# A change to a kernel

A Trainium2 kernel in Tile. Each change is traced through the code before it is run; then its result is given, and at the end why.

## The inputs

From the reference program:

~~~python
D_MODEL = 2048
BATCH = 1
SEQ = 256
DEPTH = 2
D_MIX = D_MODEL
D_SSM = D_MIX // 2
D_ATTN = D_MIX - D_SSM
SSM_GROUP = 16
N_SSM_GROUPS = D_SSM // SSM_GROUP
SSM_STATE = 64
ATTN_HEAD_DIM = 64
ATTN_V_DIM = 2 * ATTN_HEAD_DIM
N_ATTN_HEADS = D_ATTN // ATTN_V_DIM
QK_WIDTH = N_ATTN_HEADS * 2 * ATTN_HEAD_DIM
ROT_DIM = ATTN_HEAD_DIM // 4
ROPE_THETA = 500000.0
Q_BLOCK = 128
DT_MIN = 0.001
DT_MAX = 0.1
LN_EPS = 1e-5
RMS_EPS = 1e-5
DEEPNORM_ALPHA = (2.0 * DEPTH) ** 0.25
DEEPNORM_BETA = (8.0 * DEPTH) ** -0.25
PROJ_SIZES = (D_SSM, D_SSM, QK_WIDTH, QK_WIDTH, D_ATTN, D_ATTN)
D_IN_PROJ = sum(PROJ_SIZES)
PROJ_SPLITS = tuple(int(s) for s in np.cumsum(PROJ_SIZES)[:-1])
kernel_name = "hymba_s5_diffattn_deepnorm_encoder"
~~~

The reference program's inputs, by name, type and shape:

~~~text
x: float32 [1, 256, 2048]
ln_emb_g: float32 [2048]
ln_emb_b: float32 [2048]
w_in: float32 [2, 2048, 6144]
ssm_lam_re: float32 [2, 2, 64, 64]
ssm_lam_im: float32 [2, 2, 64, 64]
ssm_log_step: float32 [2, 2, 64]
ssm_b_re: float32 [2, 2, 64, 64, 16]
ssm_b_im: float32 [2, 2, 64, 64, 16]
ssm_c_re: float32 [2, 2, 64, 16, 64]
ssm_c_im: float32 [2, 2, 64, 16, 64]
ssm_d: float32 [2, 1024]
w_glu: float32 [2, 1024, 1024]
b_glu: float32 [2, 1024]
lambda_q1: float32 [2, 64]
lambda_k1: float32 [2, 64]
lambda_q2: float32 [2, 64]
lambda_k2: float32 [2, 64]
attn_norm_g: float32 [2, 128]
w_out: float32 [2, 2048, 2048]
ln_g: float32 [2, 2048]
ln_b: float32 [2, 2048]
~~~

## The kernel

This version passes the check below.

~~~python
import math
from contextlib import ExitStack
import concourse.bass as bass
import concourse.tile as tile
from concourse import mybir
from concourse._compat import with_exitstack
F32 = mybir.dt.float32
F32R = mybir.dt.float32r
AF = mybir.ActivationFunctionType
ALU = mybir.AluOpType
AX = mybir.AxisListType
D = 2048
S = 256
DEPTH = 2
G = 64
NK = 64
NH = 8
KT = 4
EPS = 1e-5
ALPHA = (2.0 * DEPTH) ** 0.25
TWO_PI = 2.0 * math.pi
MAGIC = 12582912.0
CW1 = 6.28125
CW2 = 1.9350051879882812e-3
CW3 = 3.0199159819567529e-7
C_ID, C_SEL, C_EYE, C_MF, C_MB, C_COS, C_SIN, C_HP, C_W = 0, 128, 192, 208, 209, 210, 466, 722, 723
RAW_BUFS = 4
SPLIT_AHEAD = 2
BUDGET = 1.45
@with_exitstack
def kernel_body(
    ctx: ExitStack,
    tc: tile.TileContext,
    x: bass.AP,
    ln_emb_g: bass.AP,
    ln_emb_b: bass.AP,
    w_in: bass.AP,
    ssm_lam_re: bass.AP,
    ssm_lam_im: bass.AP,
    ssm_log_step: bass.AP,
    ssm_b_re: bass.AP,
    ssm_b_im: bass.AP,
    ssm_c_re: bass.AP,
    ssm_c_im: bass.AP,
    ssm_d: bass.AP,
    w_glu: bass.AP,
    b_glu: bass.AP,
    lambda_q1: bass.AP,
    lambda_k1: bass.AP,
    lambda_q2: bass.AP,
    lambda_k2: bass.AP,
    attn_norm_g: bass.AP,
    w_out: bass.AP,
    ln_g: bass.AP,
    ln_b: bass.AP,
    consts: bass.AP,
    out: bass.AP,
):
    nc = tc.nc
    V, A, PE, GP, SY = nc.vector, nc.scalar, nc.tensor, nc.gpsimd, nc.sync
    mult, add, sub = ALU.mult, ALU.add, ALU.subtract
    sb = ctx.enter_context(tc.tile_pool(name="sb", bufs=1))
    pp = ctx.enter_context(tc.tile_pool(name="pp", bufs=1, space=bass.MemoryType.PSUM))
    def T(shape, tag, bufs=1, dt=F32):
        return sb.tile(shape, dt, tag=tag, name=tag, bufs=bufs)
    def PS(shape, tag, bufs):
        return pp.tile(shape, F32, tag=tag, name=tag, bufs=bufs)
    def tp_bank(shape):
        return PS(shape, "tp", 2)
    def ss_bank(shape):
        return PS(shape, "ss", 2)
    cst = T([128, C_W], "cst")
    SY.dma_start(cst, consts)
    ident = cst[:, C_ID:C_ID + 128]
    sel = cst[:, C_SEL:C_SEL + 64]
    eye = cst[:, C_EYE:C_EYE + 16]
    maskf = cst[:, C_MF:C_MF + 1]
    maskb = cst[:, C_MB:C_MB + 1]
    cos = cst[:, C_COS:C_COS + 256]
    sin = cst[:, C_SIN:C_SIN + 256]
    halfpi = cst[:, C_HP:C_HP + 1]
    mhalf = T([128, 2], "mhalf")
    GP.memset(mhalf, -0.5)
    xv = x[0].rearrange("(k j) d -> j k d", j=4)
    ov = out[0].rearrange("(k j) d -> j k d", j=4)
    xres = tc.dram_tile([S, D], F32, name="xres")
    rpart = tc.dram_tile([S, D], F32, name="rpart")
    u_dr = tc.dram_tile([1024, S], F32, name="u_dr")
    y_dr = tc.dram_tile([1024, S], F32, name="y_dr")
    tab_dr = tc.dram_tile([128, 5, 256], F32, name="tab_dr")
    tabs = {}
    jobs = []
    for l in range(DEPTH):
        for s in range(4):
            jobs += [(l, "in", 0, s), (l, "in", 1, s)]
        order = [2, 3]
        for hp in range(4):
            order += [8 + hp, 12 + hp, 16 + hp]
        order += list(range(20, 24)) + list(range(4, 8))
        for cb in order:
            jobs += [(l, "in", cb, s) for s in range(4)]
        for cb in range(8):
            jobs += [(l, "out", cb, 2), (l, "out", cb, 3)]
        for cb in range(4):
            jobs += [(l, "glu", cb, 0), (l, "glu", cb, 1)]
        for cb in range(8):
            jobs += [(l, "out", cb, 0), (l, "out", cb, 1)]
    raws, split = {}, {}
    def load(i):
        if i >= len(jobs):
            return
        l, kind, cb, s = jobs[i]
        src = {"in": w_in, "glu": w_glu, "out": w_out}[kind][l]
        raw = T([128, KT, 256], "raw", RAW_BUFS)
        SY.dma_start(
            raw,
            src[s * KT * 128:(s + 1) * KT * 128, cb * 256:(cb + 1) * 256].rearrange("(k p) c -> p k c", p=128),
        )
        raws[i] = raw
    def do_split(i):
        if i >= len(jobs):
            return
        raw = raws.pop(i)
        wh = T([128, KT, 256], "wh", SPLIT_AHEAD + 1, F32R)
        wl = T([128, KT, 256], "wl", SPLIT_AHEAD + 1, F32R)
        A.copy(wh, raw)
        V.tensor_tensor(wl, raw, wh.bitcast(F32), sub)
        split[i] = (wh, wl)
    def mm3(o, lh, ll, rh, rl, first, last):
        PE.matmul(o, lhsT=lh, rhs=rh, start=first, stop=False, skip_group_check=True)
        PE.matmul(o, lhsT=lh, rhs=rl, start=False, stop=False, skip_group_check=True)
        PE.matmul(o, lhsT=ll, rhs=rh, start=False, stop=last, skip_group_check=True)
    class Pair:
        def __init__(self):
            self.h = [T([128, 8, 256], f"xh{i}", 1, F32R) for i in range(1)]
            self.l = [T([128, 8, 256], f"xl{i}", 1, F32R) for i in range(1)]
        def more(self):
            self.h.append(T([128, 8, 256], "xh1", 1, F32R))
            self.l.append(T([128, 8, 256], "xl1", 1, F32R))
        def hi(self, kt):
            return self.h[kt // 8][:, kt % 8]
        def lo(self, kt):
            return self.l[kt // 8][:, kt % 8]
    def ln_tiles():
        h = T([128, 16 * 65 * 8], "H")
        r = h[:, 0:4096].rearrange("p (i d) -> p i d", i=2)
        return r, h[:, 4096:6144], h[:, 6144:8192]
    def load_gb(gt, bt, gsrc, bsrc):
        SY.dma_start(gt, gsrc.unsqueeze(0).to_broadcast([128, D]))
        SY.dma_start(bt, bsrc.unsqueeze(0).to_broadcast([128, D]))
    def ln_stats(r, i, c, st):
        V.bn_stats(st[:, i, c, :], r[:, i, c * 512:(c + 1) * 512])
    def ln_finish(r, gt, bt, st, dst):
        ms, rs = [], []
        for i in range(2):
            mv = T([128, 2], "mv", 2)
            V.bn_aggr(mv, st[:, i].rearrange("p c s -> p (c s)"))
            rstd = T([128, 1], "rstd", 2)
            GP.tensor_scalar(rstd, mv[:, 1:2], EPS, None, add)
            GP.tensor_tensor(rstd, rstd, mhalf[:, 0:1], ALU.pow)
            ms.append(mv)
            rs.append(rstd)
        X = None
        if dst is None:
            X = Pair()
            X.more()
        for c in range(4):
            cs = slice(c * 512, (c + 1) * 512)
            for i in range(2):
                V.scalar_tensor_tensor(r[:, i, cs], r[:, i, cs], ms[i][:, 0:1], gt[:, cs], sub, mult)
                V.scalar_tensor_tensor(r[:, i, cs], r[:, i, cs], rs[i], bt[:, cs], mult, add)
            if dst is None:
                SY.dma_start(xres[:, cs].rearrange("(i p) d -> p i d", p=128), r[:, :, cs])
                for k2 in range(2):
                    t = tp_bank([128, 2, 256])
                    for k in range(2):
                        kt = c * 4 + k2 * 2 + k
                        for i in range(2):
                            PE.transpose(t[:, k, i * 128:(i + 1) * 128], r[:, i, kt * 128:(kt + 1) * 128], ident)
                    kt = c * 4 + k2 * 2
                    h, lo_ = X.h[kt // 8][:, kt % 8:kt % 8 + 2], X.l[kt // 8][:, kt % 8:kt % 8 + 2]
                    A.copy(h, t)
                    V.tensor_tensor(lo_, t, h.bitcast(F32), sub)
            else:
                for j in range(4):
                    SY.dma_start(dst[j][:, cs], r[64 * (j % 2):64 * (j % 2) + 64, j // 2, cs])
        return X
    def ssm_tables():
        W = T([128, 14, 128], "a8", 3)
        tab = T([128, 16, 128], "a8", 3)
        lr, li, zr, zi, n, t0, sn, cn, ar, ai, nr, cr, ci, t1 = [W[:, i, :] for i in range(14)]
        ls = T([128, 2], "p_ls")
        for l in range(2):
            ps = slice(64 * l, 64 * l + 64)
            SY.dma_start(lr[ps].rearrange("g (d p) -> g d p", d=2), ssm_lam_re[l].rearrange("d g p -> g d p"))
            SY.dma_start(li[ps].rearrange("g (d p) -> g d p", d=2), ssm_lam_im[l].rearrange("d g p -> g d p"))
            for d in range(2):
                SY.dma_start(ls[ps, d:d + 1], ssm_log_step[l, d].unsqueeze(1))
        step = T([128, 2], "p_st")
        A.activation(step, ls, AF.Exp)
        for d in range(2):
            dsl = slice(64 * d, 64 * d + 64)
            V.tensor_scalar(zr[:, dsl], lr[:, dsl], step[:, d:d + 1], None, mult)
            V.tensor_scalar(zi[:, dsl], li[:, dsl], step[:, d:d + 1], None, mult)
        mag = t1
        A.activation(mag, zr, AF.Exp)
        V.tensor_scalar(n, zi, 1.0 / TWO_PI, MAGIC, mult, add)
        V.tensor_scalar(n, n, MAGIC, None, sub)
        for cw in (CW1, CW2, CW3):
            V.scalar_tensor_tensor(zi, n, -cw, zi, mult, add)
        V.tensor_scalar(zi, zi, 3.1415925, -3.1415925, ALU.min, ALU.max)
        A.activation(sn, zi, AF.Sin)
        A.activation(t0, zi, AF.Abs)
        A.activation(cn, t0, AF.Sin, bias=halfpi, scale=-1.0)
        V.tensor_tensor(ar, mag, cn, mult)
        V.tensor_tensor(ai, mag, sn, mult)
        V.tensor_scalar(nr, ar, 1.0, None, sub)
        den = zr
        V.tensor_tensor(den, lr, lr, mult)
        V.tensor_tensor(t0, li, li, mult)
        V.tensor_tensor(den, den, t0, add)
        V.tensor_tensor(cr, nr, lr, mult)
        V.tensor_tensor(t0, ai, li, mult)
        V.tensor_tensor(cr, cr, t0, add)
        V.tensor_tensor(ci, ai, lr, mult)
        V.tensor_tensor(t0, nr, li, mult)
        V.tensor_tensor(ci, ci, t0, sub)
        V.reciprocal(den, den)
        V.tensor_tensor(tab[:, 0, :], cr, den, mult)
        V.tensor_tensor(tab[:, 4, :], ci, den, mult)
        def cmul(dr, di, pr, pi, qr, qi):
            V.tensor_tensor(dr, pr, qr, mult)
            V.tensor_tensor(t0, pi, qi, mult)
            V.tensor_tensor(dr, dr, t0, sub)
            V.tensor_tensor(di, pr, qi, mult)
            V.tensor_tensor(t0, pi, qr, mult)
            V.tensor_tensor(di, di, t0, add)
        for m in range(1, 4):
            cmul(tab[:, m, :], tab[:, 4 + m, :], tab[:, m - 1, :], tab[:, 3 + m, :], ar, ai)
        V.tensor_copy(tab[:, 8, :], ar)
        V.tensor_copy(tab[:, 12, :], ai)
        for m in range(1, 4):
            cmul(tab[:, 8 + m, :], tab[:, 12 + m, :], tab[:, 7 + m, :], tab[:, 11 + m, :], ar, ai)
        for l in range(2):
            tt = T([128, 5, 256], "tab" if l == 0 else "kx")
            tv = tt[:, 0:4, :].rearrange("p t (g j) -> p t g j", j=4)
            lv = tt[:, 4, :].rearrange("p (v o r g) -> p v o r g", v=2, o=16, r=2)
            ls_ = slice(64 * l, 64 * l + 64)
            for q in range(4):
                t = tp_bank([128, 4, 64])
                for j in range(4):
                    PE.transpose(t[:, j, :], tab[ls_, 4 * q + j, :], ident[ls_, ls_])
                for half in range(2):
                    hs = slice(64 * half, 64 * half + 64)
                    src = t[hs].rearrange("p j g -> p g j")
                    if (half == 0) == (q < 2):
                        src = src[:, :, ::-1]
                    A.copy(tv[hs, q], src)
                if q >= 2:
                    src = t[:, 3, :].rearrange("p (o g) -> p o g", g=4)
                    A.copy(lv[:, q - 2, :, 0, :], src)
                    A.mul(lv[:, q - 2, :, 1, :], src, 1.0 if q == 2 else -1.0)
            if l == 0:
                tabs[0] = tt
            else:
                SY.dma_start(tab_dr, tt)
    cz = [T([128, 2, 8, 32], f"cz{i}") for i in range(2)]
    lt = [T([128, 8, 4, 16], f"lt{i}") for i in range(1)]
    for t in cz + lt:
        GP.memset(t, 0.0)
    class Ssm:
        pass
    ssm = {}
    def ssm_load(l):
        z = ssm[l] = Ssm()
        z.ublocks = 0
        if l == 0:
            z.tab = tabs[0]
        else:
            z.tab = T([128, 5, 256], "tab")
            SY.dma_start(z.tab, tab_dr)
        nat = T([128, 2, 1024], "a8", 3)
        for ri, src in enumerate((ssm_b_re, ssm_b_im)):
            SY.dma_start(nat[64 * ri:64 * ri + 64], src[l].rearrange("d g p c -> g d (p c)"))
        cn = T([128, 2, 8, 128], "a8", 3)
        for ri, src in enumerate((ssm_c_re, ssm_c_im)):
            for d in range(2):
                SY.dma_start(
                    cn[:, ri, :, 64 * d:64 * d + 64],
                    src[l, d].rearrange("(o g) c p -> (g c) o p", o=8),
                )
        z.dd = T([128, 16], "dd")
        GP.memset(z.dd, 0.0)
        for gi in range(4):
            SY.dma_start(
                z.dd[32 * gi:32 * gi + 16, :],
                ssm_d[l].rearrange("(q g c) -> g c q", g=4, c=16)[gi],
            )
        yield 0.0, 2
        z.B = T([128, 2, 64, 16], "bh")
        z.C = T([128, 2, 64, 16], "c8")
        natv = nat.rearrange("q d (p c) -> q (d p) c", c=16)
        Bv = z.B.rearrange("p r g c -> p (r g) c")
        for q in range(4):
            t = tp_bank([128, 4, 128])
            for c in range(4):
                PE.transpose(t[:, c, :], natv[:, :, 4 * q + c], ident)
            A.copy(Bv[:, :, 4 * q:4 * q + 4], t.rearrange("p c g -> p g c"))
            yield 0.0, 1
        Cv = z.C.rearrange("p r (o g) c -> p r o (g c)", o=8)
        for ri in range(2):
            for q in range(2):
                t = tp_bank([128, 4, 128])
                for o in range(4):
                    PE.transpose(t[:, o, :], cn[:, ri, 4 * q + o, :], ident)
                A.mul(Cv[:, ri, 4 * q:4 * q + 4, :], t, 1.0 if ri == 0 else -1.0)
                yield 0.0, 1
    def part(w, z, o, tr, M, m0, m1, op, r):
        gs = slice(8 * o, 8 * o + 8)
        x2 = T([128, 8, 4, 16], "x2")
        for dst, a, m in ((x2, tr + 1, m1), (w[:, r], tr, m0)):
            t = z.tab[:, a, 32 * o:32 * o + 32].rearrange("p (g j) -> p g j", j=4)
            V.tensor_tensor(dst, t.unsqueeze(3).to_broadcast([128, 8, 4, 16]),
                            M[:, m, gs, :].unsqueeze(2).to_broadcast([128, 8, 4, 16]), mult)
        V.tensor_tensor(w[:, r], w[:, r], x2, op)
    def ssm_in(l):
        z = ssm[l]
        z.H = T([128, 16 * 65 * 8], "H").rearrange("p (q k r g) -> p q k r g", q=16, r=2, g=4)
        z.kx = T([128, 16, 7, 16], "kx")
        z.U = T([128, 32, 64], "a8", 3)
        ws = {}
        def wt(o, ri):
            return z.H[:, 2 * o + ri, 0:64].rearrange("p k r g -> p (k r g)").rearrange("p (a b) -> p a b", a=4)
        def trans(o, ri):
            t = tp_bank([128, 4, 128])
            for pr in range(4):
                PE.transpose(t[:, pr, :], ws[o][:, ri, 2 * pr:2 * pr + 2].rearrange("p g j c -> p (g j c)"), ident)
            A.copy(wt(o, ri), t)
        def kernels(o):
            w, c_ = ws[o], cz[o % 2]
            k_ps = tp_bank([128, 2, 64])
            for g in range(8):
                for ri in range(2):
                    gi = g % 4
                    PE.matmul(k_ps[32 * gi:32 * gi + 32, g // 4, :], lhsT=c_[:, ri, g, :],
                              rhs=w[:, ri, g].rearrange("p j c -> p (j c)"),
                              start=ri == 0, stop=ri == 1, tile_position=(0, 32 * gi))
            kx = z.kx[:, 2 * o:2 * o + 2].rearrange("p q m c -> p q (m c)")
            A.activation(kx[:, :, 0:64], k_ps, AF.Copy, scale=maskf)
            A.activation(kx[:, :, 64:112], k_ps[:, :, 16:64], AF.Copy, scale=maskb)
            V.scalar_tensor_tensor(kx[:, :, 48:64], k_ps[:, :, 0:16], maskb, kx[:, :, 48:64], mult, add)
        def states(o):
            ps = []
            for g2 in range(2):
                rows = slice(64 * g2, 64 * g2 + 64)
                s_ = ss_bank([128, 2, 4, 64])
                ps.append(s_)
                for ri in range(2):
                    w = wt(o, ri)
                    for pr in range(4):
                        u = z.U[rows, 4 * o + pr, :]
                        for d in range(2):
                            ds = slice(64 * d, 64 * d + 64)
                            PE.matmul(s_[ds, ri, pr, :], lhsT=w[rows, pr, ds],
                                      rhs=u if d == 0 else u[:, ::-1], start=True, stop=True)
            for g2 in range(2):
                for q in range(2):
                    A.copy(z.H[:, 2 * o + q, 1:65, :, g2::2].rearrange("p k r g -> p r g k"),
                           ps[g2][:, :, 2 * q:2 * q + 2, :])
        done = 0
        for o in range(10):
            if o < 8:
                w = ws[o] = T([128, 2, 8, 4, 16], "w4", 2)
                part(w, z, o, 0, z.B, 0, 1, sub, 0)
                gs = slice(8 * o, 8 * o + 8)
                GP.tensor_copy(cz[o % 2][0:64, :, :, 0:16], z.C[0:64, :, gs, :])
                GP.tensor_copy(cz[o % 2][64:128, :, :, 16:32], z.C[64:128, :, gs, :])
            if 0 < o <= 8:
                trans(o - 1, 1)
                kernels(o - 1)
            yield 1.8, 1
            if o < 8:
                part(ws[o], z, o, 0, z.B, 1, 0, add, 1)
                trans(o, 0)
            while done < o and done < 2 * z.ublocks:
                states(done)
                done += 1
                yield 1.8 if done == 1 else 0.3, 1
            if o == 8:
                kd = z.kx[:, :, 3, :]
                t = T([128, 16, 16], "x2")
                V.tensor_tensor(t, eye.unsqueeze(1).to_broadcast([128, 16, 16]),
                                z.dd.unsqueeze(2).to_broadcast([128, 16, 16]), mult)
                V.tensor_tensor(kd, kd, t, add)
            yield 1.8, 1
        while done < 8:
            if done < 2 * z.ublocks:
                states(done)
                done += 1
            yield 0.1, 1
        GP.memset(z.H[:, :, 0], 0.0)
    def ssm_scan(l):
        z = ssm[l]
        lam = z.tab[:, 4, :].rearrange("p (v q e) -> p v q e", v=2, q=16)
        for s in range(1, 64):
            h = z.H[:, :, s].rearrange("p q r g -> p q (r g)")
            nx = z.H[:, :, s + 1]
            a = T([128, 2, 16, 2, 4], "sa", 2)
            V.tensor_tensor(a.rearrange("p v q r g -> p v q (r g)"), lam,
                            h.unsqueeze(1).to_broadcast([128, 2, 16, 8]), mult)
            V.tensor_tensor(a[:, 0], a[:, 0], nx, add)
            V.tensor_tensor(nx, a[:, 0], a[:, 1, :, ::-1, :], add)
            yield 0.72, 0
    def ssm_out(l):
        z = ssm[l]
        y4s = {}
        hcs = T([128, 2, 2, 2, 4, 64], "bh")
        z.yT = z.yh = None
        selv = sel.rearrange("p (a b c) -> p a b c", a=2, b=2)
        ws = {}
        lps = {}
        def toep(o):
            lp = tp_bank([128, 2, 4, 2, 16])
            for q in range(2):
                kx = z.kx[:, 2 * o + q].rearrange("p m c -> p (m c)")
                for j in range(4):
                    for g2 in range(2):
                        PE.matmul(lp[64 * g2:64 * g2 + 64, q, j], lhsT=kx[:, 16 * (3 - j):16 * (3 - j) + 64],
                                  rhs=selv[:, :, g2, :], start=True, stop=True)
            for q in range(2):
                for g2 in range(2):
                    rows = slice(64 * g2, 64 * g2 + 64)
                    A.copy(lt[0][rows, 4 * q + g2:4 * q + 4:2], lp[rows, q].rearrange("p j g c -> p g j c"))
        def outputs(o):
            yp = ss_bank([128, 4, 64])
            w, hc = ws[o], hcs[:, o % 2]
            for g in range(8):
                dst = yp[64 * (g % 2):64 * (g % 2) + 64, g // 2, :]
                for ri in range(2):
                    PE.matmul(dst, lhsT=w[:, ri, g].rearrange("p j c -> p (j c)"),
                              rhs=hc[:, g // 4, ri, g % 4, :], start=ri == 0, stop=False)
                PE.matmul(dst, lhsT=lt[0][:, g].rearrange("p j c -> p (j c)"),
                          rhs=z.U[:, 4 * o + g // 2, :], start=False, stop=True)
            if o % 2 == 0:
                y4s[o // 2] = T([128, 8, 64], "ub", 2)
            A.copy(y4s[o // 2][:, 4 * (o % 2):4 * (o % 2) + 4, :], yp)
        yv = y_dr.rearrange("(q g c) (j k) -> g j c q k", g=2, c=16, j=4)
        def ready(n):
            for g2 in range(2):
                for j in range(4):
                    SY.dma_start(yv[g2, j][:, 8 * n:8 * n + 8], y4s[n][64 * g2 + 16 * j:64 * g2 + 16 * j + 16])
        def load_y():
            z.yT = T([128, 8, 256], "a8", 3)
            for n in range(2):
                SY.dma_start(z.yT[:, 4 * n:4 * n + 4],
                             y_dr[512 * n:512 * n + 512].rearrange("(o p) t -> p o t", p=128))
        def split_y():
            z.yh = T([128, 8, 256], "bh", 1, F32R)
            z.yl = T([128, 8, 256], "c8", 1, F32R)
            for c in range(4):
                cs = slice(2 * c, 2 * c + 2)
                A.activation(z.yT[:, cs], z.yT[:, cs], AF.Gelu_apprx_tanh)
            for c in range(4):
                cs = slice(2 * c, 2 * c + 2)
                A.copy(z.yh[:, cs], z.yT[:, cs])
                V.tensor_tensor(z.yl[:, cs], z.yT[:, cs], z.yh[:, cs].bitcast(F32), sub)
        for o in range(9):
            if o < 8:
                w = ws[o] = T([128, 2, 8, 4, 16], "w4", 2)
                part(w, z, o, 2, z.C, 0, 1, add, 0)
                for q in range(2):
                    hc = hcs[:, o % 2, q]
                    src = z.H[:, 2 * o + q, 0:64]
                    A.copy(hc[0:64], src[0:64].rearrange("p k r g -> p r g k"))
                    A.copy(hc[64:128], src[64:128, ::-1].rearrange("p k r g -> p r g k"))
            if o > 0:
                outputs(o - 1)
                if o % 2 == 0:
                    ready(o // 2 - 1)
            yield 1.8, 1
            if o < 8:
                part(ws[o], z, o, 2, z.C, 1, 0, sub, 1)
                toep(o)
                yield 1.8, 1
        load_y()
        yield 0.0, 2
        split_y()
        yield 2.0, 0
    swap = list(range(8, 16)) + list(range(0, 8)) + list(range(16, 32))
    def lam_of(l):
        t = T([128, 4, 64], "lv", 1)
        for i, src in enumerate((lambda_q1, lambda_k1, lambda_q2, lambda_k2)):
            SY.dma_start(t[:, i, :], src[l:l + 1, :].to_broadcast([128, 64]))
        tv = t.rearrange("p (m k) d -> p m k d", m=2)
        V.tensor_tensor(tv[:, :, 0, :], tv[:, :, 0, :], tv[:, :, 1, :], mult)
        s2 = T([128, 2], "ls2", 2)
        V.tensor_reduce(s2, tv[:, :, 0, :], AX.X, add)
        e2 = T([128, 2], "le2", 2)
        A.activation(e2, s2, AF.Exp)
        neg = T([128, 1], "nlam", 2)
        init = 0.8 - 0.6 * math.exp(-0.3 * l)
        V.scalar_tensor_tensor(neg, e2[:, 1:2], -init, e2[:, 0:1], add, sub)
        gs = T([128, 1], "gsc", 2)
        SY.dma_start(gs, attn_norm_g[l].unsqueeze(1))
        V.tensor_scalar(gs, gs, 1.0 - init, None, mult)
        return neg, gs
    def rotary(ps, tag, scale, store):
        qs = T([128, 2, 256], "qs")
        A.activation(qs, ps, AF.Copy, scale=scale)
        yield 0.0, 1
        sh = T([128, 2, 256], "sh")
        qr = store[tag] = T([128, 2, 256], tag)
        cb = cos.unsqueeze(1).to_broadcast([128, 2, 256])
        sb_ = sin.unsqueeze(1).to_broadcast([128, 2, 256])
        V.stream_shuffle(sh, qs, swap)
        V.tensor_tensor(qr, qs, cb, mult)
        yield 1.2, 1
        V.tensor_tensor(sh, sh, sb_, mult)
        V.tensor_tensor(qr, qr, sh, add)
        yield 1.2, 0
    def head(hp, h, store, v, oT, neg, gsc):
        if h:
            yield 0.0, 3
        qr, kr = store["qr"], store["kr"]
        sc = PS([128, 2, 2, 256], "sc", 1)
        for m in range(2):
            rows = slice(64 * m, 64 * m + 64)
            for i in range(2):
                PE.matmul(sc[:, m, i, :], lhsT=qr[rows, h, i * 128:(i + 1) * 128], rhs=kr[rows, h, :],
                          start=True, stop=True)
        yield 0.0, 1
        mx = T([128, 4], "mx", 2)
        V.tensor_reduce(mx, sc.rearrange("p m i k -> p (m i) k"), AX.X, ALU.max, negate=True)
        e = T([128, 2, 2, 256], "e4")
        sm = T([128, 4], "sm", 2)
        for m in range(2):
            for i in range(2):
                c = 2 * m + i
                A.activation(e[:, m, i, :], sc[:, m, i, :], AF.Exp, bias=mx[:, c:c + 1], accum_out=sm[:, c:c + 1])
        yield 1.2, 1
        rc = T([128, 4], "rc", 2)
        V.reciprocal(rc, sm)
        V.scalar_tensor_tensor(rc[:, 2:4], sm[:, 0:2], neg, rc[:, 2:4], mult, mult)
        for i in range(2):
            V.scalar_tensor_tensor(e[:, 0, i, :], e[:, 1, i, :], rc[:, 2 + i:3 + i], e[:, 0, i, :], mult, add)
        yield 0.9, 1
        tw = tp_bank([128, 2, 256])
        for i in range(2):
            for k in range(2):
                PE.transpose(tw[:, k, i * 128:(i + 1) * 128], e[:, 0, i, k * 128:(k + 1) * 128], ident)
        wT = T([128, 2, 256], "wT")
        A.copy(wT, tw)
        yield 0.0, 1
        o = ss_bank([128, 2, 128])
        for i in range(2):
            for k in range(2):
                PE.matmul(o[:, i, :], lhsT=wT[:, k, i * 128:(i + 1) * 128], rhs=v[:, k, h * 128:(h + 1) * 128],
                          start=k == 0, stop=k == 1)
        ms = T([128, 2], "ms", 2)
        sq = T([128, 2, 128], "sq")
        for i in range(2):
            A.activation(sq[:, i, :], o[:, i, :], AF.Square, scale=rc[:, i:i + 1], accum_out=ms[:, i:i + 1])
        GP.tensor_scalar(ms, ms, 1.0 / 128.0, EPS, mult, add)
        GP.tensor_tensor(ms, ms, mhalf, ALU.pow)
        GP.tensor_tensor(ms, ms, rc[:, 0:2], mult)
        on = T([128, 2, 128], "on")
        for i in range(2):
            A.activation(on[:, i, :], o[:, i, :], AF.Copy, scale=ms[:, i:i + 1])
        yield 0.0, 1
        t = tp_bank([128, 256])
        for i in range(2):
            PE.transpose(t[:, i * 128:(i + 1) * 128], on[:, i, :], ident)
        A.activation(oT[:, 2 * hp + h, :], t, AF.Copy, scale=gsc)
        yield 0.0, 0
    lanes = []
    clock = [0, 0.0]
    class Lane:
        def __init__(self, gen, prio, after=None):
            self.gen, self.prio, self.at, self.done, self.after = gen, prio, 0, False, after
            lanes.append(self)
            lanes.sort(key=lambda a: a.prio)
        def one(self):
            try:
                cost, gap = next(self.gen)
            except StopIteration:
                self.done = True
                lanes.remove(self)
                return 0.0
            self.at = clock[0] + gap
            return cost
        def ready(self):
            return self.at <= clock[0] and (self.after is None or self.after.done)
    def side(budget):
        clock[0] += 1
        clock[1] = min(clock[1] + budget, budget)
        moved = True
        while moved and clock[1] > 0:
            moved = False
            for a in list(lanes):
                if clock[1] > 0 and a.ready() and not a.done:
                    clock[1] -= a.one()
                    moved = True
                    break
    def finish(lane):
        while not lane.done:
            if lane.after is not None:
                finish(lane.after)
            lane.one()
    r, gt, bt = ln_tiles()
    for j in range(4):
        SY.dma_start(r[64 * (j % 2):64 * (j % 2) + 64, j // 2, :], xv[j])
    load_gb(gt, bt, ln_emb_g, ln_emb_b)
    for i in range(RAW_BUFS):
        load(i)
    st = T([128, 2, 4, 6], "st")
    for i in range(2):
        for c in range(4):
            ln_stats(r, i, c, st)
    for i in range(SPLIT_AHEAD):
        do_split(i)
        load(RAW_BUFS + i)
    X = ln_finish(r, gt, bt, st, None)
    ssm_tables()
    ji = 0
    def step(fn, budget=BUDGET):
        nonlocal ji
        do_split(ji + SPLIT_AHEAD)
        load(ji + SPLIT_AHEAD + RAW_BUFS)
        wh, wl = split.pop(ji)
        fn(wh, wl)
        ji += 1
        side(budget)
    def acc_bank():
        return PS([128, 2, 256], "acc", 2)
    def sub_step(acc, s, hi, lo, k0, k1, tok_major=False, budget=BUDGET):
        def fn(wh, wl):
            for m in range(2):
                ms = slice(m * 128, (m + 1) * 128)
                for k in range(KT):
                    kt = s * KT + k
                    first, last = m == 0 and kt == k0, kt == k1
                    if tok_major:
                        mm3(acc[:, m, :], hi(kt)[:, ms], lo(kt)[:, ms], wh[:, k, :], wl[:, k, :], first, last)
                    else:
                        mm3(acc[:, m, :], wh[:, k, ms], wl[:, k, ms], hi(kt), lo(kt), first, last)
        step(fn, budget)
    def block(hi, lo, n=4, tok_major=False):
        acc = acc_bank()
        for s in range(n):
            sub_step(acc, s, hi, lo, 0, n * KT - 1, tok_major)
        return acc
    l_load = Lane(ssm_load(0), 1)
    for l in range(DEPTH):
        finish(l_load)
        z = ssm[l]
        l_in = Lane(ssm_in(l), 3)
        uview = u_dr.rearrange("(q g c) (j k) -> g j c q k", g=2, c=16, j=4)
        l_in.one()
        def u_done(b, acc):
            ub = T([128, 2, 256], "ub", 2)
            A.copy(ub, acc)
            SY.dma_start(u_dr[256 * b:256 * b + 256].rearrange("(o p) t -> p o t", p=128), ub)
            for g2 in range(2):
                for j in range(4):
                    SY.dma_start(z.U[64 * g2 + 16 * j:64 * g2 + 16 * j + 16, 8 * b:8 * b + 8],
                                 uview[g2, j][:, 8 * b:8 * b + 8])
            z.ublocks = b + 1
        hi, lo = X.hi, X.lo
        acc2 = [acc_bank(), acc_bank()]
        for s in range(4):
            for b in range(2):
                sub_step(acc2[b], s, hi, lo, 0, 15)
                if s == 3:
                    u_done(b, acc2[b])
        for b in (2, 3):
            u_done(b, block(hi, lo))
        neg, gsc = lam_of(l)
        l_scan = Lane(ssm_scan(l), 5, after=l_in)
        oT = T([128, 8, 256], "a8", 3)
        store = {}
        heads = []
        for hp in range(4):
            acc = block(hi, lo)
            for a in heads:
                finish(a)
            rq = Lane(rotary(acc, "qr", 0.125, store), 0)
            rq.one()
            acc = block(hi, lo)
            finish(rq)
            rk = Lane(rotary(acc, "kr", 1.0, store), 0)
            rk.one()
            acc = block(hi, lo, tok_major=True)
            v = T([128, 2, 256], "v", 2)
            A.copy(v, acc)
            finish(rk)
            if hp == 0:
                l_out = Lane(ssm_out(l), 4, after=l_scan)
            heads = [Lane(head(hp, h, store, v, oT, neg, gsc), 1 + 0.1 * h) for h in range(2)]
        for b in range(4):
            acc = block(hi, lo)
            if b == 3:
                for a in heads:
                    finish(a)
            sg = T([128, 2, 256], "qs" if b == 3 else "sh")
            A.activation(sg, acc, AF.Silu)
            V.tensor_tensor(oT[:, 2 * b:2 * b + 2, :], oT[:, 2 * b:2 * b + 2, :], sg, mult)
        sgs = T([128, 8, 256], "a8", 3)
        for b in range(4):
            acc = block(hi, lo)
            A.activation(sgs[:, 2 * b:2 * b + 2, :], acc, AF.Silu)
        M = Pair()
        for c in range(4):
            cs = slice(2 * c, 2 * c + 2)
            A.copy(M.h[0][:, cs], oT[:, cs])
            V.tensor_tensor(M.l[0][:, cs], oT[:, cs], M.h[0][:, cs].bitcast(F32), sub)
        for cb in range(8):
            cs = slice(cb * 256, (cb + 1) * 256)
            xr = T([128, 2, 256], "xr", 2)
            SY.dma_start(xr, xres[:, cs].rearrange("(i p) d -> p i d", p=128))
            acc = acc_bank()
            for s in (0, 1):
                sub_step(acc, s, M.hi, M.lo, 0, 7, tok_major=True)
            V.scalar_tensor_tensor(xr, xr, ALPHA, acc, mult, add)
            SY.dma_start(rpart[:, cs].rearrange("(i p) d -> p i d", p=128), xr)
        finish(l_out)
        V.tensor_tensor(sgs, sgs, z.yT, mult)
        bg = T([128, 8], "bg", 2)
        SY.dma_start(bg, b_glu[l].rearrange("(o p) -> p o", p=128))
        M.more()
        for b in range(4):
            acc = block(lambda k: z.yh[:, k], lambda k: z.yl[:, k], 2)
            for m in range(2):
                o = 2 * b + m
                sg = T([128, 256], "sq")
                A.activation(sg, acc[:, m, :], AF.Sigmoid, bias=bg[:, o:o + 1])
                V.tensor_tensor(sg, sg, sgs[:, o, :], mult)
                A.copy(M.h[1][:, o, :], sg)
                V.tensor_tensor(M.l[1][:, o, :], sg, M.h[1][:, o, :].bitcast(F32), sub)
        r, gt, bt = ln_tiles()
        load_gb(gt, bt, ln_g[l], ln_b[l])
        st = T([128, 2, 4, 6], "st")
        if l + 1 < DEPTH:
            l_load = Lane(ssm_load(l + 1), 1)
        for cb in range(8):
            cs = slice(cb * 256, (cb + 1) * 256)
            xr = T([128, 2, 256], "xr", 2)
            SY.dma_start(xr, rpart[:, cs].rearrange("(i p) d -> p i d", p=128))
            acc = acc_bank()
            for s in (2, 3):
                sub_step(acc, s, M.hi, M.lo, 8, 15, tok_major=True)
            V.tensor_tensor(r[:, :, cs], xr, acc, add)
            if cb % 2:
                for i in range(2):
                    ln_stats(r, i, cb // 2, st)
        X = ln_finish(r, gt, bt, st, None if l + 1 < DEPTH else ov)
def _constants():
    import numpy as np
    f32 = np.float32
    c = np.zeros((128, C_W), f32)
    c[:, C_ID:C_ID + 128] = np.eye(128)
    for g in range(4):
        for d in range(2):
            for i in range(16):
                p = 32 * g + 16 * d + i
                c[p, C_SEL + 16 * g + i] = 1
                if d == 0:
                    c[p, C_EYE + i] = 1
                    c[p, C_MF] = 1
                else:
                    c[p, C_MB] = 1
    inv = f32(500000.0) ** (-np.arange(0, 16, 2, dtype=f32) / f32(16))
    t = np.arange(256)
    pos = (4 * (t % 64) + t // 64).astype(f32)
    ang = (inv.astype(f32)[:, None] * pos[None, :]).astype(f32)
    c[:, C_COS:C_COS + 256] = 1
    for m in range(2):
        c[64 * m:64 * m + 8, C_COS:C_COS + 256] = np.cos(ang)
        c[64 * m + 8:64 * m + 16, C_COS:C_COS + 256] = np.cos(ang)
        c[64 * m:64 * m + 8, C_SIN:C_SIN + 256] = -np.sin(ang)
        c[64 * m + 8:64 * m + 16, C_SIN:C_SIN + 256] = np.sin(ang)
    c[:, C_HP] = math.pi / 2
    return c
_INS = ['x', 'ln_emb_g', 'ln_emb_b', 'w_in', 'ssm_lam_re', 'ssm_lam_im', 'ssm_log_step',
        'ssm_b_re', 'ssm_b_im', 'ssm_c_re', 'ssm_c_im', 'ssm_d', 'w_glu', 'b_glu',
        'lambda_q1', 'lambda_k1', 'lambda_q2', 'lambda_k2', 'attn_norm_g', 'w_out', 'ln_g', 'ln_b']
_OUTS = [((1, S, D), 'float32')]
def kernel(**inputs):
    import numpy as _np
    import concourse.bacc as _bacc
    import concourse.tile as _tile
    from concourse import mybir as _mybir
    from concourse.bass_utils import run_bass_kernel_spmd as _run
    nc = _bacc.Bacc("TRN2", target_bir_lowering=False, num_devices=1)
    arrays, args = {}, []
    for name in _INS + ['consts']:
        a = _constants() if name == 'consts' else _np.ascontiguousarray(inputs[name])
        arrays[f"in_{name}_dram"] = a
        args.append(nc.dram_tensor(f"in_{name}_dram", a.shape, _mybir.dt.from_np(a.dtype), kind="ExternalInput").ap())
    for i, (shape, dtype) in enumerate(_OUTS):
        dt = _mybir.dt.from_np(_np.dtype(dtype))
        args.append(nc.dram_tensor(f"out_{i}_dram", shape, dt, kind="ExternalOutput").ap())
    with _tile.TileContext(nc) as tc:
        kernel_body(tc, *args)
    r = _run(nc, [arrays], core_ids=[0])
    got = tuple(r.results[0][f"out_{i}_dram"] for i in range(len(_OUTS)))
    return got[0]
~~~

## The check

Each version is built for the chip and then run in the instruction-level simulator with its race detector on. The run must end, and the outputs must be finite and agree with the reference within bounds. A version can fail by a data race, a semaphore race, a deadlock, NaN or inf, wrong values, a read of memory that it has not written, or a refusal by the build. The simulator fills memory that was never written with NaN and refuses most reads of bytes that still belong to an earlier tile. Tile gives a tile its slot at its first write; tiles of one tag take their slots in the order in which the code first writes them, while other ready work may be reordered; a deadlock over slots is found when the kernel is built. The race detector takes semaphore waits and drains, with what follows from them, as order. Queue order serves between TensorE's matmuls and transposes, except in the row-tile case below; on another engine it does not order a compute instruction's write after an earlier compute instruction's read, whatever the distance. It also counts as data races, when nothing orders them, two engines on one PSUM bank and 32-partition quadrant, reads included; two matmuls from different row tiles of one tiling mode into one bank and quadrant; and two Pool instructions in which different Q7 cores both read or both write the same 16 partitions, the cores being counted from each operand's start partition. A wait on an engine's compute instruction covers its earlier compute instructions. Most reads of SBUF or PSUM bytes last written under another tensor's name are refused, padding included.

## Change 1, to the kernel above

~~~diff
--- before.py
+++ after.py
@@ -57,6 +57,7 @@
     out: bass.AP,
 ):
     nc = tc.nc
+    ctx.enter_context(tc.manual_schedule())
     V, A, PE, GP, SY = nc.vector, nc.scalar, nc.tensor, nc.gpsimd, nc.sync
     mult, add, sub = ALU.mult, ALU.add, ALU.subtract
     sb = ctx.enter_context(tc.tile_pool(name="sb", bufs=1))
@@ -150,7 +151,7 @@
         SY.dma_start(bt, bsrc.unsqueeze(0).to_broadcast([128, D]))
     def ln_stats(r, i, c, st):
         V.bn_stats(st[:, i, c, :], r[:, i, c * 512:(c + 1) * 512])
-    def ln_finish(r, gt, bt, st, dst):
+    def ln_finish(r, gt, bt, st, dst, box):
         ms, rs = [], []
         for i in range(2):
             mv = T([128, 2], "mv", 2)
@@ -162,7 +163,7 @@
             rs.append(rstd)
         X = None
         if dst is None:
-            X = Pair()
+            X = box[0] = Pair()
             X.more()
         for c in range(4):
             cs = slice(c * 512, (c + 1) * 512)
@@ -181,12 +182,12 @@
                     h, lo_ = X.h[kt // 8][:, kt % 8:kt % 8 + 2], X.l[kt // 8][:, kt % 8:kt % 8 + 2]
                     A.copy(h, t)
                     V.tensor_tensor(lo_, t, h.bitcast(F32), sub)
+                yield c
             else:
                 for j in range(4):
                     SY.dma_start(dst[j][:, cs], r[64 * (j % 2):64 * (j % 2) + 64, j // 2, cs])
-        return X
     def ssm_tables():
-        W = T([128, 14, 128], "a8", 3)
+        W = T([128, 14, 128], "kx")
         tab = T([128, 16, 128], "a8", 3)
         lr, li, zr, zi, n, t0, sn, cn, ar, ai, nr, cr, ci, t1 = [W[:, i, :] for i in range(14)]
         ls = T([128, 2], "p_ls")
@@ -204,6 +205,7 @@
             V.tensor_scalar(zi[:, dsl], li[:, dsl], step[:, d:d + 1], None, mult)
         mag = t1
         A.activation(mag, zr, AF.Exp)
+        yield 1.0, 1
         V.tensor_scalar(n, zi, 1.0 / TWO_PI, MAGIC, mult, add)
         V.tensor_scalar(n, n, MAGIC, None, sub)
         for cw in (CW1, CW2, CW3):
@@ -212,6 +214,7 @@
         A.activation(sn, zi, AF.Sin)
         A.activation(t0, zi, AF.Abs)
         A.activation(cn, t0, AF.Sin, bias=halfpi, scale=-1.0)
+        yield 1.0, 1
         V.tensor_tensor(ar, mag, cn, mult)
         V.tensor_tensor(ai, mag, sn, mult)
         V.tensor_scalar(nr, ar, 1.0, None, sub)
@@ -225,6 +228,7 @@
         V.tensor_tensor(ci, ai, lr, mult)
         V.tensor_tensor(t0, nr, li, mult)
         V.tensor_tensor(ci, ci, t0, sub)
+        yield 2.0, 1
         V.reciprocal(den, den)
         V.tensor_tensor(tab[:, 0, :], cr, den, mult)
         V.tensor_tensor(tab[:, 4, :], ci, den, mult)
@@ -237,14 +241,21 @@
             V.tensor_tensor(di, di, t0, add)
         for m in range(1, 4):
             cmul(tab[:, m, :], tab[:, 4 + m, :], tab[:, m - 1, :], tab[:, 3 + m, :], ar, ai)
+            yield 1.2, 1
         V.tensor_copy(tab[:, 8, :], ar)
         V.tensor_copy(tab[:, 12, :], ai)
         for m in range(1, 4):
             cmul(tab[:, 8 + m, :], tab[:, 12 + m, :], tab[:, 7 + m, :], tab[:, 11 + m, :], ar, ai)
+            yield 1.2, 1
         for l in range(2):
-            tt = T([128, 5, 256], "tab" if l == 0 else "kx")
-            tv = tt[:, 0:4, :].rearrange("p t (g j) -> p t g j", j=4)
-            lv = tt[:, 4, :].rearrange("p (v o r g) -> p v o r g", v=2, o=16, r=2)
+            if l == 0:
+                tt = T([128, 5, 256], "tab")
+                rows = [tt[:, q, :] for q in range(5)]
+            else:
+                tt = [T([128, 2, 256], "v", 2) for _ in range(2)] + [T([128, 1, 256], "sq")]
+                rows = [tt[q // 2][:, q % 2, :] for q in range(5)]
+            tv = [rows[q].rearrange("p (g j) -> p g j", j=4) for q in range(4)]
+            lv = rows[4].rearrange("p (v o r g) -> p v o r g", v=2, o=16, r=2)
             ls_ = slice(64 * l, 64 * l + 64)
             for q in range(4):
                 t = tp_bank([128, 4, 64])
@@ -255,15 +266,17 @@
                     src = t[hs].rearrange("p j g -> p g j")
                     if (half == 0) == (q < 2):
                         src = src[:, :, ::-1]
-                    A.copy(tv[hs, q], src)
+                    A.copy(tv[q][hs], src)
                 if q >= 2:
                     src = t[:, 3, :].rearrange("p (o g) -> p o g", g=4)
                     A.copy(lv[:, q - 2, :, 0, :], src)
                     A.mul(lv[:, q - 2, :, 1, :], src, 1.0 if q == 2 else -1.0)
+                yield 0.0, 1
             if l == 0:
                 tabs[0] = tt
             else:
-                SY.dma_start(tab_dr, tt)
+                for q in range(3):
+                    SY.dma_start(tab_dr[:, 2 * q:min(2 * q + 2, 5)], tt[q])
     cz = [T([128, 2, 8, 32], f"cz{i}") for i in range(2)]
     lt = [T([128, 8, 4, 16], f"lt{i}") for i in range(1)]
     for t in cz + lt:
@@ -274,11 +287,9 @@
     def ssm_load(l):
         z = ssm[l] = Ssm()
         z.ublocks = 0
-        if l == 0:
-            z.tab = tabs[0]
-        else:
-            z.tab = T([128, 5, 256], "tab")
-            SY.dma_start(z.tab, tab_dr)
+        if l:
+            tabs[l] = T([128, 5, 256], "tab")
+            SY.dma_start(tabs[l], tab_dr)
         nat = T([128, 2, 1024], "a8", 3)
         for ri, src in enumerate((ssm_b_re, ssm_b_im)):
             SY.dma_start(nat[64 * ri:64 * ri + 64], src[l].rearrange("d g p c -> g d (p c)"))
@@ -325,9 +336,9 @@
         V.tensor_tensor(w[:, r], w[:, r], x2, op)
     def ssm_in(l):
         z = ssm[l]
+        z.tab = tabs[l]
         z.H = T([128, 16 * 65 * 8], "H").rearrange("p (q k r g) -> p q k r g", q=16, r=2, g=4)
         z.kx = T([128, 16, 7, 16], "kx")
-        z.U = T([128, 32, 64], "a8", 3)
         ws = {}
         def wt(o, ri):
             return z.H[:, 2 * o + ri, 0:64].rearrange("p k r g -> p (k r g)").rearrange("p (a b) -> p a b", a=4)
@@ -589,15 +600,18 @@
             self.at = clock[0] + gap
             return cost
         def ready(self):
-            return self.at <= clock[0] and (self.after is None or self.after.done)
+            return not self.done and self.at <= clock[0] and (self.after is None or self.after.done)
     def side(budget):
         clock[0] += 1
         clock[1] = min(clock[1] + budget, budget)
+        for a in list(lanes):
+            if a.prio < 2 and a.ready():
+                clock[1] -= a.one()
         moved = True
         while moved and clock[1] > 0:
             moved = False
             for a in list(lanes):
-                if clock[1] > 0 and a.ready() and not a.done:
+                if a.prio >= 2 and a.ready():
                     clock[1] -= a.one()
                     moved = True
                     break
@@ -619,8 +633,8 @@
     for i in range(SPLIT_AHEAD):
         do_split(i)
         load(RAW_BUFS + i)
-    X = ln_finish(r, gt, bt, st, None)
-    ssm_tables()
+    box = {}
+    ln = ln_finish(r, gt, bt, st, None, box)
     ji = 0
     def step(fn, budget=BUDGET):
         nonlocal ji
@@ -649,13 +663,18 @@
         for s in range(n):
             sub_step(acc, s, hi, lo, 0, n * KT - 1, tok_major)
         return acc
-    l_load = Lane(ssm_load(0), 1)
     for l in range(DEPTH):
-        finish(l_load)
+        next(ln)
+        X = box[0]
+        if l == 0:
+            l_load = Lane(ssm_load(0), 1)
+            l_load.one()
+            l_tab = Lane(ssm_tables(), 1)
+        else:
+            finish(l_load)
         z = ssm[l]
-        l_in = Lane(ssm_in(l), 3)
+        z.U = T([128, 32, 64], "a8", 3)
         uview = u_dr.rearrange("(q g c) (j k) -> g j c q k", g=2, c=16, j=4)
-        l_in.one()
         def u_done(b, acc):
             ub = T([128, 2, 256], "ub", 2)
             A.copy(ub, acc)
@@ -672,6 +691,10 @@
                 sub_step(acc2[b], s, hi, lo, 0, 15)
                 if s == 3:
                     u_done(b, acc2[b])
+            if s < 3:
+                next(ln)
+            if s == 2:
+                l_in = Lane(ssm_in(l), 3, after=l_tab)
         for b in (2, 3):
             u_done(b, block(hi, lo))
         neg, gsc = lam_of(l)
@@ -752,7 +775,9 @@
             if cb % 2:
                 for i in range(2):
                     ln_stats(r, i, cb // 2, st)
-        X = ln_finish(r, gt, bt, st, None if l + 1 < DEPTH else ov)
+        ln = ln_finish(r, gt, bt, st, None if l + 1 < DEPTH else ov, box)
+    for _ in ln:
+        pass
 def _constants():
     import numpy as np
     f32 = np.float32
~~~

### Trace

1. Hunks, in order.
 - `tc.manual_schedule()` is entered before the pools.
 - `ln_finish` becomes a generator, takes `box`, stores the Pair there and yields after each 512-column chunk `c`.
 - `ssm_tables` moves `W` from tag `a8` to `kx` and gains yields. The layer-1 table goes into two `v` tiles and one `sq` tile, sent to `tab_dr` by three DMAs.
 - `ssm_load` no longer sets `z.tab`; it loads `tabs[1]` when `l` is nonzero.
 - `ssm_in` sets `z.tab = tabs[l]` and loses the `z.U` allocation.
 - `ready` and `side` change: every ready lane with prio below 2 moves once per step, whatever the budget.
 - The driver runs `next(ln)` once at the head and after s = 0, 1, 2. `l_tab` is a lane, `z.U` is made in the loop, and `l_in` is created after s = 2 with `after=l_tab`. The last `ln` is drained at the end.

2. `manual_schedule`. The printed lines do not define it; its name fits keeping code order. Under code order each data wait points backwards. A cycle needs a tile whose first write precedes the last access of the tile holding its slot. The tags are walked with that in mind.

3. `ln_finish` against matmuls. Does s = 0 read X before it is written? The first `next(ln)` does c = 0, writing kt = 0..3 through `kt = c * 4 + k2 * 2 + k`. `sub_step(acc2[b], 0, ...)` reads kt 0..3. After s = 0 comes c = 1 (kt 4..7), after s = 1 c = 2, after s = 2 c = 3 (kt 12..15), which s = 3 reads. `box[0]` is set before the first yield, and `X = box[0]` follows `next(ln)`. With the fourth `next` the generator rests at its last yield with all work emitted.

 The transposes in between go to `tp` banks while the two `acc` banks hold open groups. The Trainium skill's PSUM page limits what a starting matmul clears to its own 2 KiB bank and quadrants, so partial sums in `acc` survive. The groups keep `first = m == 0 and kt == k0`, one start per bank.

4. Tag `H` (bufs 1). `r`, `gt`, `bt` live there until c = 3. `l_in` is created after the fourth `next(ln)`, and its first H write is `trans(0, 0)` in its second call. All readers of `r` precede it, in both layers. At a layer's end `load_gb` writes the next H tile after `finish(l_out)`.

5. Does layer 0 still complete `ssm_load` before `ssm_in`, with `finish(l_load)` gone? `l_load.one()` runs at clock 0 with gap 2. Its nine yields put calls 2..9 at clocks 2..9 and the end at clock 10. `l_tab` has 3 + 3 + 3 + 8 = 17 yields, calls at clocks 1..17 and the end at 18. Prio-1 lanes move regardless of budget. `l_in` waits for `l_tab.done`, so `z.B` and `z.C` are emitted eight steps earlier.

6. That count of `l_tab` yields holds: exp, sin, ci, then three cmuls, three cmuls, then two layers of four. `tabs[0] = tt` is executed in call 14, the resume after the layer-0 q = 3 yield, before `z.tab = tabs[l]` runs.

7. Tag `a8` (three slots), layer 0. First writes: nat and cn at clock 0, `tab` at `l_tab` call 4 (clock 4), U in `u_done(0, ...)` after seven sub-steps (clock 7). U is the fourth and needs a freed slot. nat is read by q = 0..3 in `l_load` calls 2..5, last at clock 5; all those transposes precede U's DMAs. cn's last transpose is at clock 9, `tab`'s at clock 17. oT is first written by a head after 28 steps, so cn has gone. sgs takes `tab`'s slot, and yT follows U's last read in `outputs(7)`. The early `tile()` call for `z.U` claims nothing, since slots go at first write.

 In layer 1 nat and cn are written after the glu blocks, when oT, sgs and yT have had their last reads.

8. Tags `kx`, `v`, `sq`. W is first written at clock 1 and last read by a cmul at about call 10; `z.kx` is first written by `kernels(0)` after `l_tab` ends. Both hold 1792 floats, so space is unchanged. The `v` tiles are written at calls 14..17 and read by DMA in the ending call (clock 18); the first attention `v` is copied after 28 steps. `sq` is next used by a head, later still.

 Is any byte sent unwritten? Rows 0..3 get both halves via `A.copy(tv[q][hs], src)`, 64 x 4 elements each. Row 4 is `lv`, filled for v = 0 at q = 2 and v = 1 at q = 3, r = 0 and 1. The slices 0:2, 2:4 and `4:min(6, 5)` match [128,2,256], [128,2,256] and [128,1,256].

9. Tag `tab`. `tabs[1]` is loaded by `ssm_load(1)` after `finish(l_out)`, so layer 0's reads precede it, and `tab_dr` was written at clock 18. Tile tracks that DRAM tile, and the Trainium skill's DMA page makes the completion semaphore the order to wait on.

10. Forced stepping of heads. Could head 1 write `e4` before head 0 has read it? Head 0 runs sc, e, rc, wT, o, t at t..t+5. Head 1 yields at t with gap 3, writes sc at t+3 (head 0's sc read at t+1) and e at t+4, after head 0's transposes of e at t+3. `finish` after four steps runs head 0 fully first. Stepped all the way, wT is rewritten no earlier than t+6, past head 0's read at t+4.

11. Remaining buffers in code order. raw: six loads with two splits leave four live. wh/wl: ji, ji+1, ji+2 are three. acc: acc2 holds both banks until `u_done`; later blocks evacuate at once. `xh0`/`xh1`: M is written after X's last block, and layer 1's X after M's last. tp, ss and x2 tiles live inside one lane call, w4 keeps two.

12. Row tiles in the tables: `tab[ls_, ...]` for layers 0 and 1 starts at partitions 0 and 64, but each `t` receives one row tile only. A reused tp slot waits for its ACT readers, which waited for the earlier transposes.

13. End of kernel: with `dst=ov` no yield is reached, and `for _ in ln: pass` runs the body once, so the output DMAs are emitted. In layer 1 `l_tab` is already done, so `l_in` is free to go.

14. Weighing. No fault was found. The riskiest new access is U taking a slot from nat at clock 7 while `ssm_load` is still going; the nat transposes ending at clock 5 close it, with the every-step line `if a.prio < 2 and a.ready():`. What stays unseen is the inside of `manual_schedule`. The forecast is a pass.

Verdict before the run: it passes the check (chance of passing: 83 in 100).

### Result

The version passed the check.

## Why change 1 passed

A near version deadlocked:

~~~text
DeadlockException: Deadlock detected!
Tile H_6742 (needed by I-6790, InstTensorCopy from kernel.py::349) is waiting for a slot of tag 'H' (without tag= or offset=, a tile's tag is its name) of pool 'sb' (bufs=1); all of that tag's slots are held by H_6086.
Tile tp_6803 (needed by I-6804, InstMatmult from kernel.py::180) is waiting for a slot of tag 'tp' (without tag= or offset=, a tile's tag is its name) of pool 'pp' (bufs=2); all of that tag's slots are held by tp_6785, tp_6796.
[cut]
~~~

From that version to this one:

~~~diff
--- before.py
+++ after.py
@@ -675,5 +675,4 @@
         z = ssm[l]
         z.U = T([128, 32, 64], "a8", 3)
-        l_in = Lane(ssm_in(l), 3, after=l_tab)
         uview = u_dr.rearrange("(q g c) (j k) -> g j c q k", g=2, c=16, j=4)
         def u_done(b, acc):
@@ -693,5 +692,8 @@
                 if s == 3:
                     u_done(b, acc2[b])
-            next(ln, None)
+            if s < 3:
+                next(ln)
+            if s == 2:
+                l_in = Lane(ssm_in(l), 3, after=l_tab)
         for b in (2, 3):
             u_done(b, block(hi, lo))
~~~

The place most exposed is tag `H` (one buffer). It holds `r`, `gt` and `bt` until `ln_finish` has emitted chunk c = 3; then `ssm_in` takes it, first writing in its second call, at `A.copy(wt(o, ri), t)` inside `trans(0, 0)`. Here `next(ln)` runs at the head and after s = 0, 1, 2, and `l_in` is created after the fourth, so each access to `r` is emitted before that copy.

The near version made `l_in` before the s loop. In layer 0 that is harmless, since `after=l_tab` holds it until clock 18. In layer 1 `l_tab` is done, so `side` runs the first call after the first sub-step and the second after the second, both before `next(ln, None)` emits c = 1.

The message fits, likely so: H_6742 at I-6790 is the `trans` copy, waiting for H_6086, the tile of `r`. tp_6785 is the bank that copy should empty, tp_6796 is c = 1's first bank, its `A.copy` queued behind I-6790, and tp_6803 its second, wanted by `PE.transpose`. The rest of `r` cannot be emitted past the blocked copy. That slots are granted at first write comes from the check's terms; that the emitted order is kept is printed nowhere, but the message agrees with it.

On a chip. No chip run of this version is shown, and a pass in the simulator leaves that open.

The trace in hindsight. The forecast was right, and step 4 decided it: `l_in` "is created after the fourth `next(ln)`", and `H` is first written in its second call, in both layers. Step 14 names U in `a8` as the riskiest access, while the near version broke at `H`, already closed in step 4.

Two counts are off. Step 5, "eight steps earlier": the last `z.C` copy is emitted at clock 9 and `l_in` may start at clock 18, so nine. Step 8, "about call 10": calls 1 to 3 end at exp, sin and `ci`, 4 to 6 and 7 to 9 are the cmuls, so W is last read in call 9. Neither alters a conclusion.

Step 2 guessed `manual_schedule` from its name; the near version's message agrees with code order.

To carry over. When a generator that still reads a single-buffer tile is interleaved with lanes, under a schedule that keeps code order, find for every layer the call in which a lane first writes that tag and check that the generator's last access is emitted earlier; a gate such as `after=l_tab` protects only until that lane is done.
